# A change to a kernel

A Trainium2 kernel in Tile. Each change is traced through the code before it is run; then its result is given, and at the end why.

## The inputs

From the reference program:

~~~python
D_MODEL = 1024
BATCH = 1
SEQ = 256
DEPTH = 1
HGRN_HEADS = 8
HGRN_DK = D_MODEL // HGRN_HEADS
HGRN_DV = D_MODEL // HGRN_HEADS
HGRN_CHUNK = 64
MOBA_HEADS = 8
MOBA_HD = D_MODEL // MOBA_HEADS
MOBA_BLOCK = 256
MOBA_TOPK = 3
MOBA_QCHUNK = 16
ROPE_THETA = 10000.0
D_FF = ((8 * D_MODEL + 3 * 256 - 1) // (3 * 256)) * 256
N_PROJ = 2 * HGRN_HEADS * HGRN_DK + 2 * HGRN_HEADS * HGRN_DV + 3 * MOBA_HEADS * MOBA_HD + 2 * D_MODEL
DN_ALPHA = (2.0 * DEPTH) ** 0.25
DN_BETA = (8.0 * DEPTH) ** -0.25
LN_EPS = 1e-5
RMS_EPS = 1e-6
kernel_name = 'hybrid_hgrn2_moba_deepnorm'
_drawn_inputs = setup_inputs
def setup_inputs(seed: int = 0) -> dict:
    key = jax.random.key(seed)
    ks = jax.random.split(key, 16)
    def nrm(k, shape, scale):
        return jax.random.normal(k, shape, jnp.float32) * scale
    d_a = HGRN_HEADS * HGRN_DV
    d_b = MOBA_HEADS * MOBA_HD
    return {
        'x': nrm(ks[0], (BATCH, SEQ, D_MODEL), 1.0),
        'w_in': nrm(ks[1], (DEPTH, D_MODEL, N_PROJ), D_MODEL ** -0.5),
        'lb_logits': nrm(ks[2], (DEPTH + 1, HGRN_HEADS * HGRN_DK), 0.1),
        'hgrn_norm_w': 1.0 + nrm(ks[3], (DEPTH, d_a), 0.02),
        'w_branch_a': nrm(ks[4], (DEPTH, d_a, D_MODEL), d_a ** -0.5),
        'w_branch_b': nrm(ks[5], (DEPTH, d_b, D_MODEL), d_b ** -0.5),
        'b_gate': nrm(ks[6], (DEPTH, 2 * D_MODEL), 0.1),
        'w_out': nrm(ks[7], (DEPTH, D_MODEL, D_MODEL), D_MODEL ** -0.5 * DN_BETA),
        'ln1_w': 1.0 + nrm(ks[8], (DEPTH, D_MODEL), 0.02),
        'ln1_b': nrm(ks[9], (DEPTH, D_MODEL), 0.02),
        'w_ffn_in': nrm(ks[10], (DEPTH, D_MODEL, 2 * D_FF), D_MODEL ** -0.5),
        'w_ffn_down': nrm(ks[11], (DEPTH, D_FF, D_MODEL), D_FF ** -0.5 * DN_BETA),
        'ln2_w': 1.0 + nrm(ks[12], (DEPTH, D_MODEL), 0.02),
        'ln2_b': nrm(ks[13], (DEPTH, D_MODEL), 0.02),
    }
def setup_inputs(seed=0):
    import zlib
    import numpy as np
    out = dict(_drawn_inputs(seed))
    spreads = {}
    factors = {'lb_logits': 8.0,
     'hgrn_norm_w': 24.97,
     'b_gate': 7.994,
     'ln1_w': 2.88,
     'ln1_b': 2.726,
     'ln2_w': 24.012,
     'ln2_b': 22.881,
     'w_branch_b': 3.19}
    for name, (base, spread) in spreads.items():
        noise = np.random.default_rng([zlib.crc32(name.encode()), seed]).standard_normal(out[name].shape)
        drawn = base * np.exp(spread * noise) if base else spread * noise
        out[name] = jnp.asarray(drawn.astype(out[name].dtype))
    for name, factor in factors.items():
        out[name] = (out[name] * factor).astype(out[name].dtype)
    return out
~~~

## The kernel

This version passes the check below. Parts that the changes do not touch are left out, as marked.

~~~python
import math
from contextlib import ExitStack
import numpy as np
import concourse.bass as bass
import concourse.tile as tile
from concourse import mybir
from concourse._compat import with_exitstack
F32 = mybir.dt.float32
F32R = mybir.dt.float32r
U32 = mybir.dt.uint32
AF = mybir.ActivationFunctionType
ALU = mybir.AluOpType
PSUM = bass.MemoryType.PSUM
P = 128
T = 256
NT = T // P
D = 1024
KC = D // P
H = 8
FF = 2816
NF = FF // P
LEVELS = 7
ALPHA = 2.0 ** 0.25
LN_EPS = 1e-5
RMS_EPS = 1e-6
SCALE = P ** -0.5
NEG = -1e30
LOOKAHEAD = 3
WARM = 7 * [128] + [64]
FIRST = 256
EARLY = 4
HOLD_IN = 2
BLOCKS = 32
HQ_WIDE = 3
HOLD_DOWN = 3
SUMS = 2
ORDERED = 2
LAGS = (0,1,3,5)
DOWN = "SSPSTSTSPPP"
SUMS_AFTER = (8,12)
FAST = tuple(range(2, 2 + len(DOWN) - DOWN.count("P")))
PLAIN = tuple(q for q in range(NF // 2) if q not in FAST)
SEQUENCE = [PLAIN[DOWN[:i].count("P")] if s == "P" else FAST[i - DOWN[:i].count("P")] for i, s in enumerate(DOWN)]
AHEAD = [q for q, s in zip(SEQUENCE, DOWN) if s == "T"]
C_ID = 0
C_COS = C_ID + P
C_SIN = C_COS + T
C_CAUSAL = C_SIN + T
C_MASK = C_CAUSAL + 3 * P
C_END = C_MASK + LEVELS * P
ORDER = np.concatenate([np.arange(P), np.arange(T - 1, P - 1, -1)])
def shape_constants():
    c = np.zeros((P, C_END), np.float32)
    i = np.arange(P)
    c[:, C_ID:C_ID + P] = np.eye(P, dtype=np.float32)
    c[:, C_CAUSAL:C_CAUSAL + P] = np.where(i[None, :] <= i[:, None], 0.0, NEG)
    c[:, C_CAUSAL + 2 * P:C_MASK] = np.where(i[None, :] >= i[:, None], 0.0, NEG)
    half = P // 2
    inv = np.float32(10000.0) ** (-np.arange(half, dtype=np.float32) / np.float32(half))
    ang = np.arange(T, dtype=np.float32)[:, None] * inv.astype(np.float32)[None, :]
    cos = np.cos(ang.astype(np.float64)).astype(np.float32)[ORDER].T
    sin = np.sin(ang.astype(np.float64)).astype(np.float32)[ORDER].T
    c[:, C_COS:C_COS + T] = np.concatenate([cos, cos], 0)
    c[:, C_SIN:C_SIN + T] = np.concatenate([-sin, sin], 0)
    for l in range(LEVELS):
        n = 2 ** l
        b, r = i >> (l + 1), (i >> l) & 1
        m = (b[:, None, None, None] == np.arange(64 // n)[None, :, None, None]) & \
            (r[:, None, None, None] == np.arange(2)[None, None, :, None]) & np.ones((1, 1, 1, n), bool)
        c[:, C_MASK + l * P:C_MASK + (l + 1) * P] = m.reshape(P, P)
    return c
def plan():
    tiles = []
    def add(w, k0, kn, c0, n, held=False):
        tiles.append((w, k0, kn, c0 if isinstance(c0, tuple) else (c0,), n, held))
    def feat(w, c0, n):
        for c in range(c0, c0 + n, 256):
            add(w, 0, 8, c, 256)
    def tok(w, c0, n):
        for c in range(c0, c0 + n, 512):
            add(w, 0, 4, c, 512)
            add(w, 4, 4, c, 512)
# ... lines 83 to 104 left out
    for q in SEQUENCE:
        add("w_ffn_down", 2 * q, 2, 0, 1024)
    return tiles
@with_exitstack
def hybrid_layer_kernel(ctx: ExitStack, tc, x, xw, vecs, bias, wts, ln1_w, ln1_b, ln2_w, ln2_b, consts, out):
    nc = tc.nc
    pool = lambda name, bufs, **kw: ctx.enter_context(tc.tile_pool(name=name, bufs=bufs, **kw))
# ... lines 112 to 118 left out
    mm = pool("mm", 4, space=PSUM)
    aux = pool("aux", 4, space=PSUM)
    def slot(name, dt=F32):
        return big.tile([P, 2048], dt, tag="s8", name=name)
    def r32(ap):
        return ap.bitcast(F32)
    class Pair:
        def __init__(self, name):
            self.parts = [slot(f"{name}{i}", F32R).rearrange("p (k u t) -> p k u t", k=KC // 2, u=2)
                          for i in range(2)]
        def __getitem__(self, key):
            u, ks, ts = key
            if isinstance(ks, int):
                i, ks = divmod(ks, KC // 2)
            else:
                i, k0 = divmod(ks.start, KC // 2)
                ks = slice(k0, k0 + ks.stop - ks.start)
            return self.parts[i][:, ks, u, ts]
        def both(self, k):
            i, k = divmod(k, KC // 2)
            return self.parts[i][:, k, :, :]
        class Part:
            def __init__(self, pair, u):
                self.pair, self.u = pair, u
            def __getitem__(self, key):
                _, ks, ts = key
                return self.pair[self.u, ks, ts]
    loads = []
    tiles = plan()
    down = {t[1] // 2: i for i, t in enumerate(tiles) if t[0] == "w_ffn_down"}
    up = [t[3][0] // P for t in tiles]
    for i, (w, k0, k, _, _, held) in enumerate(tiles):
        fast = w == "w_ffn_down" and k0 // 2 in FAST
        loads += [(i, k, held, kind) for kind in (("corners", "sums") if fast else ("plain",))]
        if w == "w_ffn_in" and up[i] - NF in SUMS_AFTER:
            loads.append((down[AHEAD[SUMS_AFTER.index(up[i] - NF)]], 2, False, "ahead"))
# ... lines 155 to 159 left out
    spilled = {down[q]: dram.tile([P, 2048], F32, tag=f"sums{q}", name=f"spill{q}") for q in AHEAD}
    state = {"next": 0}
    def split(dst_h, dst_l, src):
        nc.scalar.copy(dst_h, src)
        nc.vector.tensor_sub(dst_l, src, r32(dst_h))
    def ks_of(pieces):
        at = np.cumsum((0,) + tuple(pieces))
        return [slice(int(a), int(b)) for a, b in zip(at[:-1], at[1:])]
    def stage(pieces=None, eng=nc.vector):
        i = state["next"]
        if i >= len(loads):
            return
        state["next"] += 1
        i, k, held, kind = loads[i]
        if kind != "plain":
            list(stage_fast(i, kind))
            return
        src = wts[i].rearrange("p (k c) -> p k c", k=k)
        view = lambda z: z.rearrange("p (k c) -> p k c", k=k)
        raw = view(wraw.tile([P, 2048], F32, tag="raw", name=f"raw{i}"))
        if held:
            h, l = view(slot(f"wh{i}", F32R)), view(slot(f"wl{i}", F32R))
        else:
            h = view(whi.tile([P, 2048], F32R, tag="h", name=f"wh{i}"))
            l = view(wlo.tile([P, 2048], F32R, tag="l", name=f"wl{i}"))
        if i in held_down:
            last_raw.append(raw)
        for ks in ks_of(pieces or (k,)):
            nc.sync.dma_start(raw[:, ks, :], src[:, ks, :])
            nc.scalar.copy(h[:, ks, :], raw[:, ks, :])
            yield
            eng.tensor_sub(l[:, ks, :], raw[:, ks, :], r32(h[:, ks, :]))
            yield
        ready.append((h, l))
    def stage_fast(i, kind):
        view = lambda z: z.rearrange("p (b c) -> p b c", b=4)
        def make_sums(b):
            y, z = corners[i] = [v.rearrange("p (b c) -> p b c", b=2) for v in (
                cst[:, C_COS:C_COS + D], cp.tile([P, D], F32, tag="mv1", name=f"sums{i}"))]
            nc.vector.tensor_sub(y, b[:, 1:3, :], b[:, 0:1, :].to_broadcast([P, 2, 512]))
            yield
            nc.vector.tensor_add(z[:, 0, :], b[:, 2, :], y[:, 0, :])
            nc.vector.tensor_sub(z[:, 1, :], b[:, 3, :], z[:, 0, :])
        raw = lambda: view(wraw.tile([P, 2048], F32, tag="raw", name=f"raw{kind}{i}"))
        if kind == "ahead":
# ... lines 205 to 207 left out
            for n, z in enumerate(corners.pop(i)):
                nc.gpsimd.dma_start(view(spilled[i])[:, 2 * n:2 * n + 2, :], z)
            return
        h = whi.tile([P, 2048], F32R, tag="h", name=f"wh{kind}{i}")
        l = wlo.tile([P, 2048], F32R, tag="l", name=f"wl{kind}{i}")
        if kind == "corners":
            b = raw()
            n = 1 if i in spilled else 0
            nc.sync.dma_start(b[:, n:4, :], view(wts[i])[:, n:4, :])
            sums = make_sums(b) if n == 0 else iter(())
            next(sums, None)
            h, l = view(h)[:, 0:3, :], view(l)[:, 0:3, :]
            nc.scalar.copy(h, b[:, 1:4, :])
            yield
            list(sums)
            nc.vector.tensor_sub(l, b[:, 1:4, :], r32(h))
            yield
        elif i in spilled:
            z = raw()
            nc.sync.dma_start(z, view(spilled[i]))
            h, l = view(h), view(l)
            nc.scalar.copy(h, z)
            yield
            nc.vector.tensor_sub(l, z, r32(h))
            yield
        else:
            h, l = view(h), view(l)
            for z, bs in zip(corners.pop(i), (slice(0, 2), slice(2, 4))):
                nc.scalar.copy(h[:, bs, :], z)
                yield
                nc.vector.tensor_sub(l[:, bs, :], z, r32(h[:, bs, :]))
                yield
        ready.append((h, l))
    def fetch(ahead=LOOKAHEAD):
        while state["next"] < len(loads) and len(ready) < 1 + ahead:
            list(stage())
        return ready.pop(0)
    def prefetch(n):
        for _ in range(n):
            list(stage())
    xp = Pair("xp")
    xTh, xTl = Pair.Part(xp, 0), Pair.Part(xp, 1)
    vec = cp.tile([P, 3 * H], F32, tag="vec", name="vec")
    cst = cp.tile([P, C_END], F32, tag="cst", name="cst")
# ... lines 252 to 254 left out
    sin = cst[:, C_SIN:C_SIN + T]
    masks = cst[:, C_MASK:C_END].bitcast(U32).rearrange("p (l t) -> p l t", l=LEVELS)
    ones = cp.tile([P, P], F32R, tag="ones", name="ones")
    half = cp.tile([P, 4], F32, tag="half", name="half")
    nw = vec[:, 16:24]
    lb = cp.tile([P, 2 * H], F32, tag="lb", name="lb")
    def lower_bounds():
        lbm = cp.tile([P, 4 * H], F32, tag="lbm", name="lbm")
        nc.vector.tensor_max(lbm[:, 0:H], vec[:, 0:H], vec[:, H:2 * H])
        nc.vector.tensor_sub(lbm[:, H:2 * H], vec[:, 0:H], lbm[:, 0:H])
        nc.vector.tensor_sub(lbm[:, 2 * H:3 * H], vec[:, H:2 * H], lbm[:, 0:H])
        lbe = cp.tile([P, 4 * H], F32, tag="lbe", name="lbe")
        nc.scalar.activation(lbe[:, 0:2 * H], lbm[:, H:3 * H], AF.Exp)
        nc.vector.tensor_add(lbe[:, 2 * H:3 * H], lbe[:, 0:H], lbe[:, H:2 * H])
        nc.vector.reciprocal(lbe[:, 3 * H:4 * H], lbe[:, 2 * H:3 * H])
        nc.vector.tensor_mul(lb[:, 0:H], lbe[:, 0:H], lbe[:, 3 * H:4 * H])
        nc.vector.tensor_scalar(lb[:, H:2 * H], lb[:, 0:H], -1.0, 1.0, op0=ALU.mult, op1=ALU.add)
    def feat_pair(name, ah=None, al=None):
        ah, al = (xTh, xTl) if ah is None else (ah, al)
        wh, wl = fetch()
        ps = mm.tile([P, 2, T], F32, tag="mm", name=name)
        for f in range(2):
            feat_steps(ps[:, f, :], wh, wl, f, ah, al, range(KC))
        return ps
    def wide_pair(name, a, p, tag, twos=0):
        wh, wl = fetch()
        pss = []
        for f in range(2):
            ps = p.tile([P, 2, T], F32, tag=tag, name=f"{name}{f}")
            wcol = slice(f * P, (f + 1) * P)
            n = twos if f == 0 else 0
            for ks in [(k, k + 1) for k in range(0, 2 * n, 2)] + [(k,) for k in range(2 * n, KC)]:
                for k in ks:
# ... lines 288 to 291 left out
            pss.append(ps)
        return pss
    def feat_steps(ps, wh, wl, f, ah, al, ks, k0=0):
        wcol = slice(f * P, (f + 1) * P)
        for k in ks:
            kk = k0 + k
            nc.tensor.matmul(ps, wh[:, k, wcol], ah[:, kk, :], start=(kk == 0), stop=False)
            nc.tensor.matmul(ps, wh[:, k, wcol], al[:, kk, :], start=False, stop=False)
            nc.tensor.matmul(ps, wl[:, k, wcol], ah[:, kk, :], start=False, stop=(kk == KC - 1))
    def feat_first(pss, k, wh, wl):
        kk = k % 2
        for fs in [(0, 1), range(2, 8)] if k == 0 else [range(8)]:
            for f in fs:
                wcol, ps, first = slice(f * P, (f + 1) * P), pss[f], k == 0
                if k < 2:
                    nc.tensor.matmul(ps[:, 0, :], wh[:, kk, wcol], xTh[:, k, :], start=first, stop=False)
                    nc.tensor.matmul(ps[:, 1, :], wh[:, kk, wcol], xTl[:, k, :], start=False, stop=False)
                else:
                    nc.tensor.matmul(ps, wh[:, kk, wcol], xp.both(k), start=False, stop=False)
            for f in fs:
                wcol = slice(f * P, (f + 1) * P)
                nc.tensor.matmul(pss[f][:, 0, :], wl[:, kk, wcol], xTh[:, k, :], start=False, stop=False)
    def feat_last(pss, wh, wl):
        for f, ps in enumerate(pss):
            wcol = slice(f * P, (f + 1) * P)
            last = (KC - 2, KC - 1)
            for ks in (last,) if f == 0 else [(k,) for k in last]:
                for k in ks:
                    nc.tensor.matmul(ps, wh[:, k % 2, wcol], xp.both(k), start=False, stop=False)
                for k in ks:
                    nc.tensor.matmul(ps[:, 0, :], wl[:, k % 2, wcol], xTh[:, k, :], start=False,
                                     stop=(k == KC - 1))
    def tok_chunk(name, evac, ah=None, al=None):
        ah, al = (xTh, xTl) if ah is None else (ah, al)
        pss = [mm.tile([P, 512], F32, tag="mm", name=f"{name}_{t}") for t in range(NT)]
        for q in range(2):
            wh, wl = fetch()
            for t in range(NT):
                ts = slice(t * P, (t + 1) * P)
                for k in range(4):
                    kk = 4 * q + k
                    nc.tensor.matmul(pss[t], ah[:, kk, ts], wh[:, k, :], start=(kk == 0), stop=False)
                    nc.tensor.matmul(pss[t], al[:, kk, ts], wh[:, k, :], start=False, stop=False)
                    nc.tensor.matmul(pss[t], ah[:, kk, ts], wl[:, k, :], start=False, stop=(kk == KC - 1))
            if q == 1:
                for t in range(NT):
                    evac(t, pss[t])
            yield
    halves = lambda z: z.rearrange("p (u h t) -> p u h t", u=NT, h=H)
    Fg, Kt, Qg = halves(slot("Fg")), halves(slot("Kt")), halves(slot("Qg"))
    by_half = lambda ps: ps.rearrange("p (u t) -> p u t", u=NT)
    def add_parts(dst, ps):
        nc.scalar.copy(dst, by_half(ps[:, 1, :]))
        nc.vector.tensor_add(dst, by_half(ps[:, 0, :]), dst)
    def forget(h):
        nc.scalar.activation(Kt[:, :, h, :], Fg[:, :, h, :], AF.Sigmoid, scale=-1.0)
        nc.scalar.activation(Fg[:, :, h, :], Fg[:, :, h, :], AF.Sigmoid)
        nc.vector.tensor_scalar(Fg[:, :, h, :], Fg[:, :, h, :], lb[:, H + h:H + h + 1], lb[:, h:h + 1],
                                op0=ALU.mult, op1=ALU.add)
    ET = mybir.EngineType
    with tc.manual_schedule(engines={ET.PE, ET.DVE, ET.Activation}):
        first = [slot(f"xw{k}")[:, 0:T + D] for k in range(KC)]
        cuts = [[0, FIRST, D], [0, D // 2, D]] + [[0, D]] * (KC - 2)
        for k in range(KC):
            cut = [0] + [T + c for c in cuts[k][1:]]
            if k == 0:
                nc.scalar.dma_start(first[0][:, 0:T], xw[:, 0, 0:T])
                cut[0] = T
            for c0, c1 in zip(cut[:-1], cut[1:]):
                nc.sync.dma_start(first[k][:, c0:c1], xw[:, k, c0:c1])
        nc.sync.dma_start(vec, vecs)
        act = cp.tile([P, 2], F32, tag="act", name="act")
        one = nc.const_aps.tensor(1.0, [P, P], F32)
        nc.vector.memset(act, 0.0)
        nc.scalar.activation(act[:, 0:1], act[:, 1:2], AF.Exp)
        nc.scalar.copy(ones, one)
        warm = aux.tile([P, P], F32, tag="aux", name="warm")
        for n in WARM:
            nc.tensor.matmul(warm[:, 0:n], one, one[:, 0:n], start=True, stop=True)
        nc.vector.memset(half, -0.5)
        hf = [p.tile([P, NT, T], F32, tag=tag, name=f"hf{f}")
              for f, (p, tag) in enumerate([(mm, "mm")] * 4 + [(aux, "aux")] * 4)]
        for i in range(KC // 2):
            wh, wl = [p.tile([P, 2048], F32R, tag=tag, name=f"f{tag}{i}").rearrange("p (k c) -> p k c", k=2)
                      for p, tag in ((whi, "h"), (wlo, "l"))]
            for k in range(2 * i, 2 * i + 2):
                split(xTh[:, k, :], xTl[:, k, :], first[k][:, 0:T])
                for c0, c1 in zip(cuts[k][:-1], cuts[k][1:]):
                    split(wh[:, k % 2, c0:c1], wl[:, k % 2, c0:c1], first[k][:, T + c0:T + c1])
                if k < KC - 2:
                    feat_first(hf, k, wh, wl)
        feat_last(hf, wh, wl)
        lower_bounds()
        list(stage((4, 4)))
        add = lambda fs: [add_parts(Fg[:, :, f, :], hf[f]) for f in fs]
        add((0, 1))
        prefetch(1)
        add((2, 3))
        for f in range(4):
            forget(f)
        add(range(4, 8))
        for f in range(4, 8):
            forget(f)
    tc.keep_in_program_order(nc.sync.dma_start(cst, consts))
    for j in range(4):
        sg = sm.tile([P, 2, T], F32, tag="sg", name=f"sgq{j}")
        sgs = [by_half(sg[:, f, :]) for f in range(2)]
        if j < HQ_WIDE:
            for f, ps in enumerate(wide_pair(f"hq{j}", xp, mm, "mm")):
                z = Qg[:, :, 2 * j + f, :]
                add_parts(z, ps)
                nc.scalar.activation(sgs[f], z, AF.Sigmoid)
            qs = [Qg[:, :, 2 * j + f, :] for f in range(2)]
        else:
            ps = feat_pair(f"hq{j}")
            nc.scalar.activation(sg, ps, AF.Sigmoid)
            qs = [by_half(ps[:, f, :]) for f in range(2)]
        for f in range(2):
            h = 2 * j + f
            nc.vector.scalar_tensor_tensor(Qg[:, :, h, :], qs[f], lb[:, H + h:H + h + 1], sgs[f],
                                           op0=ALU.mult, op1=ALU.mult)
    hv = slot("hv").rearrange("p (t d) -> p t d", t=NT)
    hgs = slot("hgs").rearrange("p (t d) -> p t d", t=NT)
    yah = slot("yah", F32R).rearrange("p (h t) -> p h t", h=H)
    yal = slot("yal", F32R).rearrange("p (h t) -> p h t", h=H)
    def free_view(ap, offset, dims):
        return bass.AP(ap.tensor, ap.offset + offset, [ap.ap[0]] + dims)
    def earlier(z, n, h0=0, nh=H):
        return free_view(z, h0 * P, [[P, nh], [2 * n, 64 // n], [H * P + n, NT], [1, n]])
    def later(z, n, h0=0, nh=H):
        return free_view(z, h0 * P + n, [[P, nh], [2 * n, 64 // n], [H * P - n, NT], [1, n]])
    def hgrn_steps():
        Qt, SD = halves(slot("Qt")), halves(slot("SD"))
        Tt = slot("Tt")
        nc.vector.tensor_mul(Qt, Qg, Fg)
        up, down = slice(0, P // 2), slice(P // 2, P)
        kq, half_sum, kqp = slot("kq"), slot("hs"), slot("kqp", F32R)
        def fold(dst, src, cols, a, b):
            s = half_sum[a, cols]
            nc.scalar.copy(s, src[b, :])
            nc.vector.tensor_add(s, src[a, :], s)
            nc.scalar.copy(dst[a, :], s)
            nc.vector.tensor_sub(dst[b, :], s, r32(dst[a, :]))
        flat = lambda z: z.rearrange("p u h t -> p (u h t)")
        nc.vector.tensor_mul(kq, flat(Kt), flat(Qg))
        fold(kqp, kq, slice(0, 2048), up, down)
        yield
        for g in range(4):
            ps = aux.tile([P, 4, P], F32, tag="aux", name=f"sd{g}")
            cs = slice(g * 512, (g + 1) * 512)
            row = ps.rearrange("p h t -> p (h t)")
            nc.tensor.matmul(row, ones, kqp[:, cs], start=True, stop=True)
            nc.vector.tensor_tensor(SD[:, g // 2, 4 * (g % 2):4 * (g % 2) + 4, :], ps,
                                    ident[:, None, :].to_broadcast([P, 4, P]), op=ALU.mult)
        yield
        tot, size = Fg, NT * H * P
        off = 0
        for l in range(LEVELS):
            n = 2 ** l
            nb = 64 // n
            flat = lambda z: z.rearrange("p h b u i -> p (h b) u i")
            if l == 0:
                pr = klp.tile([P, H * P], F32, tag="kl", name="pr")
                prp = slot("prp", F32R)[:, 0:H * P]
                nc.vector.tensor_mul(pr.rearrange("p (a u i) -> p a u i", u=NT, i=n),
                                     flat(later(Qt, n)), flat(earlier(Kt, n)))
                fold(prp, pr, slice(0, H * P), down, up)
            else:
                KL = klp.tile([P, H, P], F32, tag="kl", name=f"kl{l}")
                nc.scalar.copy(KL.rearrange("p h (b u i) -> p h b u i", u=NT, i=n), earlier(Kt, n))
            for g in range(2):
                ps = aux.tile([P, 4, P], F32, tag="aux", name=f"sc{l}_{g}")
                if l == 0:
                    row, cs = ps.rearrange("p h t -> p (h t)"), slice(g * 512, (g + 1) * 512)
                    nc.tensor.matmul(row, ones, prp[:, cs], start=True, stop=True)
                for a in range(4 if l > 0 else 0):
                    h = 4 * g + a
                    nc.tensor.matmul(ps[:, a, :], KL[:, h, :], later(Qt, n, h, 1), start=True, stop=True)
                if n >= BLOCKS:
                    for b in range(nb):
                        for u in range(NT):
                            r0 = (2 * b + u) * n
                            c0 = 2 * b * n + (1 - u) * n
                            rows = slice(r0, r0 + n)
                            nc.scalar.copy(SD[rows, u, 4 * g:4 * g + 4, c0:c0 + n], ps[rows, :, r0:r0 + n])
                    continue
                m = masks[:, l, :].rearrange("p (b u i) -> p b u i", u=NT, i=n)
                nc.vector.copy_predicated(later(SD, n, 4 * g, 4),
                                          m[:, None, :, :, :].to_broadcast([P, 4, nb, NT, n]),
                                          ps.rearrange("p a (b u i) -> p a b u i", u=NT, i=n))
            first = free_view(tot, 0, [[2, H * nb], [size // NT + 1, NT], [0, n]])
            second = free_view(tot, 1, [[2, H * nb], [size // NT - 1, NT], [0, n]])
            nc.vector.tensor_mul(flat(later(Qt, n)), flat(later(Qt, n)), first)
            nc.vector.tensor_mul(flat(earlier(Kt, n)), flat(earlier(Kt, n)), second)
            if l < LEVELS - 1:
                nxt = Tt[:, off:off + size // 2]
                nc.vector.tensor_mul(nxt, free_view(tot, 0, [[2, size // 2]]), free_view(tot, 1, [[2, size // 2]]))
                off += size // 2
                tot, size = nxt, size // 2
            yield
        SL = klp.tile([P, H, P], F32, tag="kl", name="SL")
        for g in range(2):
            ps = aux.tile([P, 4, P], F32, tag="aux", name=f"sc7_{g}")
            for a in range(4):
                nc.tensor.matmul(ps[:, a, :], Kt[:, 0, 4 * g + a, :], Qt[:, 1, 4 * g + a, :], start=True, stop=True)
            nc.scalar.copy(SL[:, 4 * g:4 * g + 4, :], ps)
        yield
        on = slot("on").rearrange("p (t d) -> p t d", t=NT)
        for g in range(2):
            for u in range(NT):
                ps = aux.tile([P, 4, P], F32, tag="aux", name=f"o{g}{u}")
                for a in range(4):
                    h = 4 * g + a
                    hd = slice(h * P, (h + 1) * P)
                    if u == 1:
                        nc.tensor.matmul(ps[:, a, :], SL[:, h, :], hv[:, 0, hd], start=True, stop=False)
                    nc.tensor.matmul(ps[:, a, :], SD[:, u, h, :], hv[:, u, hd], start=(u == 0), stop=True)
                sq = sm.tile([P, 4, P], F32, tag="sg", name=f"sq{g}{u}")
                nc.scalar.activation(sq, ps, AF.Square)
                st = sm.tile([P, 12], F32, tag="ost", name=f"ost{g}{u}")
                nc.vector.reduce_sum(st[:, 0:4], sq, axis=mybir.AxisListType.X)
                nc.vector.tensor_scalar(st[:, 4:8], st[:, 0:4], 1.0 / P, RMS_EPS, op0=ALU.mult, op1=ALU.add)
                nc.gpsimd.tensor_tensor(st[:, 8:12], st[:, 4:8], half, op=ALU.pow)
                for a in range(4):
                    hd = slice((4 * g + a) * P, (4 * g + a + 1) * P)
                    nc.vector.scalar_tensor_tensor(on[:, u, hd], ps[:, a, :], st[:, 8 + a:9 + a], hgs[:, u, hd],
                                                   op0=ALU.mult, op1=ALU.mult)
            yield
            for j in range(2):
                h0 = 4 * g + 2 * j
                pt = aux.tile([P, 2, T], F32, tag="aux", name=f"ot{g}{j}")
                for a in range(2):
                    for u in range(NT):
                        hd = slice((h0 + a) * P, (h0 + a + 1) * P)
                        nc.tensor.transpose(pt[:, a, u * P:(u + 1) * P], on[:, u, hd], ident)
                for a in range(2):
                    h = h0 + a
                    nc.scalar.activation(yah[:, h, :], pt[:, a, :], AF.Copy, scale=nw[:, h:h + 1])
                    nc.vector.scalar_tensor_tensor(yal[:, h, :], pt[:, a, :], nw[:, h:h + 1], r32(yah[:, h, :]),
                                                   op0=ALU.mult, op1=ALU.subtract)
        yield
    class Steps:
        def __init__(self):
            self.gens = []
        def step(self, n=1):
            for _ in range(n):
                while self.gens:
                    try:
                        next(self.gens[0])
                        break
                    except StopIteration:
                        self.gens.pop(0)
        def drain(self):
            while self.gens:
                self.step()
    side = Steps()
    side.gens.append(hgrn_steps())
    side.step()
    for c in range(2):
        for _ in tok_chunk(f"hi{c}", lambda t, ps: nc.scalar.copy(hv[:, t, c * 512:(c + 1) * 512], ps)):
            pass
    for c in range(2):
        cs = slice(c * 512, (c + 1) * 512)
        for q, _ in enumerate(tok_chunk(f"hg{c}", lambda t, ps: nc.scalar.activation(hgs[:, t, cs], ps, AF.Silu))):
            side.step(2 if c == 0 and q == 0 else 1)
    mv = slot("mv", F32R)
    mvh, mvl = mv[:, 0:D], mv[:, D:2 * D]
    mv1 = cp.tile([P, D], F32, tag="mv1", name="mv1")
    def values(c):
        cs = slice(c * 512, (c + 1) * 512)
        def evac(t, ps):
            if t == 0:
                split(mvh[:, cs], mvl[:, cs], ps)
            else:
                nc.scalar.copy(mv1[:, cs], ps)
        for _ in tok_chunk(f"mv{c}", evac):
            side.step()
    values(0)
    def gates(name, b0, late=False):
        bgr = cp.tile([P, D], F32, tag="bgr", name=f"b{name}")
        tc.keep_in_program_order(nc.sync.dma_start(bgr, bias[:, b0:b0 + D]))
        g = slot(name).rearrange("p (t d) -> p t d", t=NT)
        for c in range(2):
            cs = slice(c * 512, (c + 1) * 512)
            def evac(t, ps):
                nc.vector.tensor_add(g[:, t, cs], ps, bgr[:, cs])
                if not late:
                    nc.scalar.activation(g[:, t, cs], g[:, t, cs], AF.Sigmoid)
            for _ in tok_chunk(f"{name}{c}", evac):
                side.step()
        return g
    gb = gates("gb", D)
    qT = slot("qT").rearrange("p (h t) -> p h t", h=H)
    kT = slot("kT").rearrange("p (h t) -> p h t", h=H)
    ybh = slot("ybh", F32R).rearrange("p (h t) -> p h t", h=H)
    ybl = slot("ybl", F32R).rearrange("p (h t) -> p h t", h=H)
    def rope_pair(nm, dst, j):
        if j == 0:
            ps = feat_pair(f"m{nm}{j}")
        else:
            ps = sm.tile([P, 2, T], F32, tag="sg", name=f"z{nm}{j}")
            for f, parts in enumerate(wide_pair(f"m{nm}{j}", xp, mm, "mm", int(nm == "k" or j > 1))):
                nc.scalar.copy(ps[:, f, :], parts[:, 1, :])
                nc.vector.tensor_add(ps[:, f, :], parts[:, 0, :], ps[:, f, :])
        hs = slice(2 * j, 2 * j + 2)
        bc = lambda z: z[:, None, :].to_broadcast([P, 2, T])
        tmp = sm.tile([P, 2, T], F32, tag="sg", name=f"rt{nm}{j}")
        nc.scalar.copy(tmp[0:64], ps[64:P])
        nc.scalar.copy(tmp[64:P], ps[0:64])
        nc.vector.tensor_mul(dst[:, hs, :], ps, bc(cos))
        nc.gpsimd.tensor_mul(tmp, tmp, bc(sin))
        nc.gpsimd.tensor_add(dst[:, hs, :], dst[:, hs, :], tmp)
    def moba_head(h, keys):
        kh, kl = [keys[:, 2 * (h % 2) + z, :] for z in range(2)]
        qh, ql = [sm.tile([P, P], F32R, tag=f"q{z}", name=f"q{z}{h}") for z in "hl"]
# ... lines 607 to 609 left out
        ps = aux.tile([P, 3 * P], F32, tag="aux", name=f"s{h}")
        nc.tensor.matmul(ps[:, 0:P], qT[:, h, 0:P], kT[:, h, 0:P], start=True, stop=True)
        nc.tensor.matmul(ps[:, P:3 * P], qh, kh, start=True, stop=False)
        nc.tensor.matmul(ps[:, P:3 * P], qh, kl, start=False, stop=False)
        nc.tensor.matmul(ps[:, P:3 * P], ql, kh, start=False, stop=True)
        s = sm.tile([P, 3 * P], F32, tag="ms", name=f"ms{h}")
        st = sm.tile([P, 8], F32, tag="st", name=f"st{h}")
        nc.vector.tensor_tensor(s, ps, causal, op=ALU.add)
        nc.vector.reduce_max(st[:, 0:1], s[:, 0:P], axis=mybir.AxisListType.X)
        nc.vector.reduce_max(st[:, 1:2], s[:, P:3 * P], axis=mybir.AxisListType.X)
        nc.vector.tensor_scalar(st[:, 2:4], st[:, 0:2], -SCALE, None, op0=ALU.mult)
        p = s
        nc.scalar.activation(p[:, 0:P], s[:, 0:P], AF.Exp, bias=st[:, 2:3], scale=SCALE, accum_out=st[:, 4:5])
        nc.scalar.activation(p[:, P:3 * P], s[:, P:3 * P], AF.Exp, bias=st[:, 3:4], scale=SCALE, accum_out=st[:, 5:6])
        nc.vector.reciprocal(st[:, 6:8], st[:, 4:6])
        nc.vector.tensor_scalar(p[:, 0:P], p[:, 0:P], st[:, 6:7], None, op0=ALU.mult)
        nc.vector.tensor_scalar(p[:, P:3 * P], p[:, P:3 * P], st[:, 7:8], None, op0=ALU.mult)
        yield
        pt = aux.tile([P, 3 * P], F32, tag="aux", name=f"pt{h}")
        for b in range(3):
            nc.tensor.transpose(pt[:, b * P:(b + 1) * P], p[:, b * P:(b + 1) * P], ident)
        pTh = sm.tile([P, T], F32R, tag="pTh", name=f"pTh{h}")
        pTl = sm.tile([P, T], F32R, tag="pTl", name=f"pTl{h}")
        p1 = sm.tile([P, P], F32, tag="pT", name=f"p1{h}")
        split(pTh, pTl, pt[:, 0:T])
        nc.scalar.copy(p1, pt[:, T:3 * P])
        yield
        hd = slice(h * P, (h + 1) * P)
        po = aux.tile([P, T], F32, tag="aux", name=f"po{h}")
        nc.tensor.matmul(po, mvh[:, hd], pTh, start=True, stop=False)
        nc.tensor.matmul(po, mvl[:, hd], pTh, start=False, stop=False)
        nc.tensor.matmul(po[:, P:T], mv1[:, hd], p1, start=False, stop=False)
        nc.tensor.matmul(po, mvh[:, hd], pTl, start=False, stop=True)
        split(ybh[:, h, :], ybl[:, h, :], po)
        yield
    def moba_heads(lags):
        keys = klp.tile([P, 4, T], F32R, tag="kl", name="keys")
        heads, n = [moba_head(h, keys) for h in range(H)], H
        for i in range(n + lags[-1]):
            for lag in lags[::-1]:
                if 0 <= i - lag < n:
                    next(heads[i - lag])
            yield
    for c in range(2):
# ... lines 654 to 660 left out
        if c == 0:
            side.gens.append(moba_heads(LAGS))
    ga = gates("ga", 0, late=True)
    side.step()
    nc.scalar.activation(ga, ga, AF.Sigmoid)
    for c in range(2):
        cs = slice(c * 512, (c + 1) * 512)
        for _ in tok_chunk(f"za{c}", lambda t, ps: nc.vector.tensor_mul(ga[:, t, cs], ps, ga[:, t, cs]), yah, yal):
# ... lines 669 to 672 left out
    def merge_transposed(c):
        for t in range(NT):
            pt = mm.tile([P, 4, P], F32, tag="mm", name=f"mt{c}{t}")
            for a in range(4):
                nc.tensor.transpose(pt[:, a, :], ga[:, t, c * 512 + a * P:c * 512 + (a + 1) * P], ident)
            ks, ts = slice(4 * c, 4 * c + 4), slice(t * P, (t + 1) * P)
            split(mTh[:, ks, ts], mTl[:, ks, ts], pt)
    def merge_chunk(c):
        cs = slice(c * 512, (c + 1) * 512)
        def merge(t, ps):
            nc.vector.tensor_mul(gb[:, t, cs], ps, gb[:, t, cs])
            nc.vector.tensor_add(ga[:, t, cs], ga[:, t, cs], gb[:, t, cs])
        return tok_chunk(f"zb{c}", merge, ybh, ybl)
    for _ in merge_chunk(0):
        pass
    def bcast(name, w, b):
        t = slot(name).rearrange("p (a d) -> p a d", a=2)
        nc.gpsimd.dma_start(t[:, 0, :], w[0].partition_broadcast(P))
        nc.gpsimd.dma_start(t[:, 1, :], b[0].partition_broadcast(P))
        return t
    def rows_pass(parts, lhs, t, tiles, ktot, first=0):
        ts = slice(t * P, (t + 1) * P)
        lh, ll = lhs
        for ps, n0 in parts:
            ns = slice(n0, n0 + ps.shape[1])
            for k0, wh, wl in tiles:
                for k in range(2):
                    kk = k0 + k
                    nc.tensor.matmul(ps, lh(kk)[:, ts], wh[:, k, ns], start=(kk == first), stop=False)
                    nc.tensor.matmul(ps, lh(kk)[:, ts], wl[:, k, ns], start=False, stop=False)
                    nc.tensor.matmul(ps, ll(kk)[:, ts], wh[:, k, ns], start=False, stop=(kk == ktot - 1))
    def layer_norm(name, t, parts, res, wb, r):
        stats = sm.tile([P, len(parts), 6], F32, tag="bst", name=f"{name}s{t}")
        for i, (ps, n0) in enumerate(parts):
# ... lines 707 to 709 left out
        ag = sm.tile([P, 4], F32, tag="bag", name=f"{name}a{t}")
        nc.vector.bn_aggr(ag[:, 0:2], stats)
        nc.vector.tensor_scalar(ag[:, 2:3], ag[:, 1:2], LN_EPS, None, op0=ALU.add)
        nc.gpsimd.tensor_tensor(ag[:, 3:4], ag[:, 2:3], half[:, 0:1], op=ALU.pow)
        halves = [slice(0, 512), slice(512, D)]
# ... lines 715 to 720 left out
    def row_parts(name, widths, n0=0):
        parts = []
        for i, (p, w) in enumerate(widths):
            parts.append((p.tile([P, w], F32, tag="aux" if p is aux else "mm", name=f"{name}{i}"), n0))
            n0 += w
        return parts
    xr = slot("xr").rearrange("p (t d) -> p t d", t=NT)
    nc.gpsimd.dma_start(xr, x.rearrange("(t p) d -> p t d", p=P))
# ... lines 729 to 734 left out
    def fast_parts(i):
        if i == 0:
            tiles = [klp.tile([P, H * P], F32R, tag="kl", name="ash"), cp.tile([P, D], F32R, tag="bgr", name="asl")]
        else:
            both = slot(f"as{i}", F32R)
            tiles = [both[:, 0:1024], both[:, 1024:2048]]
        return [z[:, 0:7 * P].rearrange("p (b t) -> p b t", b=7) for z in tiles]
    act_fast = {}
    def norm1(t):
        layer_norm("n1", t, pss[t], xr[:, t, :], wb1, x1[:, t, :])
    def norm1_transpose(t):
        ts = slice(t * P, (t + 1) * P)
        for g in range(2):
            ps = mm.tile([P, 4, P], F32, tag="mm", name=f"x1t{t}{g}")
            for a in range(4):
                k = 4 * g + a
                nc.tensor.transpose(ps[:, a, :], x1[:, t, k * P:(k + 1) * P], ident)
            ks = slice(4 * g, 4 * g + 4)
            split(x1p[0, ks, ts], x1p[1, ks, ts], ps)
    class FfnEarly:
        def __init__(self, t, i, tiles):
            self.t, self.i, self.j, self.tiles = t, i, 2 * i, tiles
            self.ts = slice(t * P, (t + 1) * P)
            self.ps = mm.tile([P, 2, 256], F32, tag="mm", name=f"fe{self.j}{t}")
        def product(self, q):
            (wh, wl), ps, ts = self.tiles[2 * self.i + q], self.ps, self.ts
            for k in range(4):
                kk = 4 * q + k
                nc.tensor.matmul(ps, x1p[0, kk, ts], wh[:, k, :], start=(kk == 0), stop=False)
                nc.tensor.matmul(ps, x1p[1, kk, ts], wh[:, k, :], start=False, stop=False)
                nc.tensor.matmul(ps, x1p[0, kk, ts], wl[:, k, :], start=False, stop=(kk == KC - 1))
        def silu(self):
            self.sg = sm.tile([P, 256], F32, tag="sg", name=f"se{self.j}{self.t}")
            nc.scalar.activation(self.sg, self.ps[:, 0, :], AF.Silu)
            nc.vector.tensor_mul(self.sg, self.sg, self.ps[:, 1, :])
        def transpose(self):
            pt = aux.tile([P, 2, P], F32, tag="aux", name=f"fet{self.j}{self.t}")
            for a in range(2):
                nc.tensor.transpose(pt[:, a, :], self.sg[:, a * P:(a + 1) * P], ident)
            a = act_plain[self.j // 2]
            split(a[:, 0, :, self.ts], a[:, 1, :, self.ts], pt)
    lhs = (lambda kk: mTh[:, kk, :], lambda kk: mTl[:, kk, :])
    pss = [row_parts(f"wo{t}", [(aux, 512)] * 2) for t in range(NT)]
    with tc.manual_schedule(engines={ET.PE, ET.DVE, ET.Activation}):
        for q, _ in enumerate(merge_chunk(1)):
# ... lines 780 to 823 left out
    def ffn_step(j):
        q = j // 2
        z = room[:, q % 2]
        gate, up = [z[:, b:b + 4, :].rearrange("p (f t) c -> p f (t c)", f=2) for b in (0, 4)]
        for nm, p, tag, s in [("g", mm, "mm", gate), ("u", aux, "aux", up)]:
            for f, ps in enumerate(wide_pair(f"f{nm}{j}", x1p, p, tag)):
                nc.scalar.copy(s[:, f, :], ps[:, 1, :])
                nc.vector.tensor_add(s[:, f, :], ps[:, 0, :], s[:, f, :])
            if nm == "g":
                nc.scalar.activation(s, s, AF.Silu)
        nc.vector.tensor_mul(gate, gate, up)
        if q in PLAIN:
            split(act_plain[q][:, 0], act_plain[q][:, 1], gate)
            return
        nc.vector.tensor_add(z[:, 4, :], z[:, 0, :], z[:, 2, :])
        nc.vector.tensor_sub(z[:, 5, :], z[:, 4, :], z[:, 1, :])
# ... lines 840 to 845 left out
    with tc.manual_schedule(engines={ET.PE, ET.DVE, ET.Activation}):
# ... lines 847 to 849 left out
        bank = lambda p, n: p.tile([P, 512], F32, tag="aux" if p is aux else "mm", name=n)
        p2, p4, p1, p5 = [bank(mm, f"wp{i}") for i in (2, 4, 1, 5)]
        p7, p3, wd0, p6 = [bank(aux, f"wp{i}") for i in (7, 3, 0, 6)]
        shared = (p1, p5, p6, p7)
        lhs = (lambda kk: act_plain[kk // 2][:, 0, kk % 2, :], lambda kk: act_plain[kk // 2][:, 1, kk % 2, :])
# ... lines 855 to 859 left out
        def fast(q):
            ah, al = act_fast[q]
            for products in [((p1, 0, 0), (p2, 2, 2), (p3, 6, 1)),
                             ((p4, 1, 3), (p5, 3, 0), (p6, 4, 2), (p7, 5, 1))]:
                wh, wl = fetch()
                for ps, a, b in products:
                    stop = q == FAST[-1] and (ps in shared or ps is p2)
                    nc.tensor.matmul(ps, ah[:, a, :], wh[:, b, :], start=(q == begins[id(ps)]), stop=False)
                    nc.tensor.matmul(ps, ah[:, a, :], wl[:, b, :], start=False, stop=False)
                    nc.tensor.matmul(ps, al[:, a, :], wh[:, b, :], start=False, stop=stop)
        def into_residual():
            u = slot("u").rearrange("p (b c) -> p b c", b=4)
            first, second = slice(0, 512), slice(512, D)
            res = lambda t, ns, z: nc.vector.scalar_tensor_tensor(x1[:, t, ns], x1[:, t, ns], ALPHA, z,
                                                                  op0=ALU.mult, op1=ALU.add)
            nc.scalar.copy(u[:, 0, :], p1)
            res(1, second, p1)
            nc.vector.tensor_add(u[:, 1, :], p6, u[:, 0, :])
# ... lines 878 to 884 left out
        for i, q in enumerate(SEQUENCE):
            if q in FAST:
                fast(q)
                if q == FAST[-1]:
                    into_residual()
                continue
            tile_q = [(2 * q,) + fetch()]
            if i < len(SEQUENCE) - HOLD_DOWN:
                for part in late:
                    rows_pass([part], lhs, 1, tile_q, first=2 * begins[id(part[0])], **ends)
            else:
                held += tile_q
            for part in early:
                rows_pass([part], lhs, 0, tile_q, first=2 * begins[id(part[0])], **ends)
        y = slot("y").rearrange("p (t d) -> p t d", t=NT)
        z, spare = [slot("z")[:, i:i + D] for i in (0, D)]
# ... lines 901 to 905 left out
        sums = sm.tile([P, 2 * HOLD_DOWN], F32, tag="bst", name="wsum")
        for i, (raw, (k0, wh, wl)) in enumerate(zip(last_raw, held)):
# ... lines 908 to 910 left out
            for k in range(2):
                nc.scalar.activation(spare[:, 0:512], raw[:, k, 512:D], AF.Copy, accum_out=sums[:, 2 * i + k:2 * i + k + 1])
            c = sums[:, 2 * i:2 * i + 2].unsqueeze(2).to_broadcast([P, 2, SUMS])
            nc.scalar.copy(eh[:, :, D - 768:], c)
            nc.gpsimd.tensor_tensor(el[:, :, D - 768:], c, r32(eh[:, :, D - 768:]), op=ALU.subtract)
            edges.append((k0, eh, el))
        def total(dst, t, ns, ps, st):
            nc.vector.scalar_tensor_tensor(dst, x1[:, t, ns], 1.0, ps, op0=ALU.mult, op1=ALU.add, accum_out=st)
        def centred(dst, src, ns, neg):
            nc.vector.scalar_tensor_tensor(dst[:, ns], src, neg, wb2[:, 0, ns], op0=ALU.add, op1=ALU.mult)
        def squares(src, ns, bias, st):
            nc.scalar.activation(spare[:, ns], src, AF.Square, bias=bias, scale=D ** -0.5, accum_out=st)
        def scaled(dst, src, ns, rstd, t):
            nc.vector.scalar_tensor_tensor(dst[:, ns], src[:, ns], rstd, wb2[:, 1, ns], op0=ALU.mult, op1=ALU.add)
            nc.sync.dma_start(out[t * P:(t + 1) * P, ns], dst[:, ns])
        st, sv = [sm.tile([P, 12], F32, tag="n2", name=f"n2sum{t}") for t in range(NT)]
        col = lambda z, i: z[:, i:i + 1]
        edge = p1[:, 0:width]
        more = aux.tile([P, 256], F32, tag="aux", name="more")
        r = y[:, 1, :]
        total(r[:, last], 1, last, p2[:, 256:512], col(sv, 8))
        total(r[:, quarter], 1, quarter, p2[:, 0:256], col(sv, 9))
        rows_pass([(p3, 0)], lhs, 1, held[0:1], first=None, **ends)
        opened = held[0][1][:, 0, 0:width]
        nc.tensor.matmul(edge, ones, opened, start=True, stop=False)
        nc.tensor.matmul(more, ones, opened[:, 0:256], start=True, stop=False)
        nc.scalar.copy(edge[:, 0:256], r[:, last])
        nc.scalar.copy(edge[:, 256:], nc.const_aps.tensor(0.0, [P, SUMS], F32))
        nc.scalar.copy(more, r[:, quarter])
        rows_pass([(p3, 0)], lhs, 1, held[1:], first=None, **ends)
        rows_pass([(edge, 0)], lhs, 1, edges, first=None, **ends)
        rows_pass([(more, 512)], lhs, 1, held, first=None, **ends)
        r = y[:, 0, :]
        for i, (ns, ps) in enumerate(zip(halves, (wd0, p4))):
# ... lines 945 to 974 left out
_INS = ['x', 'xw', 'vecs', 'bias', 'wts', 'ln1_w', 'ln1_b', 'ln2_w', 'ln2_b', 'consts']
def kernel(**inputs):
# ... lines 977 to 986 left out
    given['wts'] = np.stack([
        np.concatenate([given[w][0][k0 * P:(k0 + kn) * P, c:c + n] for c in c0], 1)
        .reshape(kn, P, -1).transpose(1, 0, 2).reshape(P, -1)
        for w, k0, kn, c0, n, _ in plan()])
    nc = _bacc.Bacc("TRN2", target_bir_lowering=False, num_devices=1, dynamic_dma_scratch_size=4096)
    arrays, args = {}, []
    for name in _INS:
        a = np.ascontiguousarray(given[name])
        arrays[f"in_{name}_dram"] = a
        args.append(nc.dram_tensor(f"in_{name}_dram", a.shape, mybir.dt.from_np(a.dtype), kind="ExternalInput").ap())
    args.append(nc.dram_tensor("out_0_dram", (T, D), F32, kind="ExternalOutput").ap())
    with tile.TileContext(nc, schedule_with_timeline_sim=True) as tc:
        hybrid_layer_kernel(tc, *args)
    r = _run(nc, [arrays], core_ids=[0])
    got = np.empty((1, T, D), np.float32)
    got[0, ORDER] = r.results[0]["out_0_dram"]
    return got
~~~

## The check

Each version is built for the chip and then run in the instruction-level simulator with its race detector on. The run must end, and the outputs must be finite and agree with the reference within bounds. A version can fail by a data race, a semaphore race, a deadlock, NaN or inf, wrong values, a read of memory that it has not written, or a refusal by the build. The simulator fills memory that was never written with NaN and refuses most reads of bytes that still belong to an earlier tile. Tile gives a tile its slot at its first write; tiles of one tag take their slots in the order in which the code first writes them, while other ready work may be reordered; a deadlock over slots is found when the kernel is built.

## Change 1, to the kernel above

~~~diff
--- before.py
+++ after.py
@@ -420,6 +420,10 @@
         return free_view(z, h0 * P, [[P, nh], [2 * n, 64 // n], [H * P + n, NT], [1, n]])
     def later(z, n, h0=0, nh=H):
         return free_view(z, h0 * P + n, [[P, nh], [2 * n, 64 // n], [H * P - n, NT], [1, n]])
+    def later_half(z, n, h, c):
+        if n == 64:
+            return free_view(z, h * P + n + c * (H * P - n), [[1, n]])
+        return free_view(z, h * P + n + c * 64, [[2 * n, 32 // n], [H * P - n, NT], [1, n]])
     def hgrn_steps():
         Qt, SD = halves(slot("Qt")), halves(slot("SD"))
         Tt = slot("Tt")
@@ -459,26 +463,36 @@
             else:
                 KL = klp.tile([P, H, P], F32, tag="kl", name=f"kl{l}")
                 nc.scalar.copy(KL.rearrange("p h (b u i) -> p h b u i", u=NT, i=n), earlier(Kt, n))
-            for g in range(2):
-                ps = aux.tile([P, 4, P], F32, tag="aux", name=f"sc{l}_{g}")
-                if l == 0:
+            m = masks[:, l, :]
+            if l == 0:
+                for g in range(2):
+                    ps = aux.tile([P, 4, P], F32, tag="aux", name=f"sc{l}_{g}")
                     row, cs = ps.rearrange("p h t -> p (h t)"), slice(g * 512, (g + 1) * 512)
                     nc.tensor.matmul(row, ones, prp[:, cs], start=True, stop=True)
-                for a in range(4 if l > 0 else 0):
-                    h = 4 * g + a
-                    nc.tensor.matmul(ps[:, a, :], KL[:, h, :], later(Qt, n, h, 1), start=True, stop=True)
+                    nc.vector.copy_predicated(later(SD, n, 4 * g, 4),
+                                              m.rearrange("p (b u i) -> p b u i", u=NT, i=n)[:, None, :, :, :]
+                                              .to_broadcast([P, 4, nb, NT, n]),
+                                              ps.rearrange("p a (b u i) -> p a b u i", u=NT, i=n))
+            else:
+                ps = aux.tile([P, H, 64], F32, tag="aux", name=f"sc{l}")
+                for h in range(H):
+                    for c in range(2):
+                        own = slice(c * 64, (c + 1) * 64)
+                        nc.tensor.matmul(ps[own, h, :], KL[:, h, own], later_half(Qt, n, h, c),
+                                         start=True, stop=True)
                 if n >= BLOCKS:
                     for b in range(nb):
                         for u in range(NT):
                             r0 = (2 * b + u) * n
                             c0 = 2 * b * n + (1 - u) * n
                             rows = slice(r0, r0 + n)
-                            nc.scalar.copy(SD[rows, u, 4 * g:4 * g + 4, c0:c0 + n], ps[rows, :, r0:r0 + n])
-                    continue
-                m = masks[:, l, :].rearrange("p (b u i) -> p b u i", u=NT, i=n)
-                nc.vector.copy_predicated(later(SD, n, 4 * g, 4),
-                                          m[:, None, :, :, :].to_broadcast([P, 4, nb, NT, n]),
-                                          ps.rearrange("p a (b u i) -> p a b u i", u=NT, i=n))
+                            nc.scalar.copy(SD[rows, u, :, c0:c0 + n], ps[rows, :, r0 % 64:r0 % 64 + n])
+                else:
+                    part = [[2 * n, 32 // n], [n, NT], [1, n]]
+                    nc.vector.copy_predicated(
+                        free_view(SD, n, [[P, H], [64, 2], [2 * n, 32 // n], [H * P - n, NT], [1, n]]),
+                        free_view(m, 0, [[0, H], [64, 2]] + part),
+                        free_view(ps, 0, [[64, H], [0, 2]] + part))
             first = free_view(tot, 0, [[2, H * nb], [size // NT + 1, NT], [0, n]])
             second = free_view(tot, 1, [[2, H * nb], [size // NT - 1, NT], [0, n]])
             nc.vector.tensor_mul(flat(later(Qt, n)), flat(later(Qt, n)), first)
~~~

### Trace

1. The diff, hunk by hunk.
- Hunk 1 adds `later_half(z, n, h, c)`, a view of `Qt` for head h and column half c, used as the moving operand.
- Hunk 2a hoists `m = masks[:, l, :]`; level 0 keeps its two `aux` tiles `sc0_g`, the `ones` matmul and the `copy_predicated`.
- Hunk 2b, levels 1 to 6: one `aux` tile `ps` of [P, 8, 64] replaces two of [P, 4, 128]; 16 matmuls write `ps[own, h, :]` from `KL[:, h, own]`.
- Hunk 2c, n >= 32: the ScalarE copies cover all 8 heads and read columns `r0 % 64`.
- Hunk 2d, n < 32: one `copy_predicated` with three hand-built views of `SD`, `m` and `ps`.

2. Level 0. With n = 1, nb = 64, the three operands are the same expressions as the removed lines, inside the same g loop. `m` is only rearranged later than before. The values are identical.

3. Does `later_half` select the right half of `later`? For one head `later` starts at `h*P + n` with dims [2n, 64/n], [H*P - n, 2], [1, n]; column index j = b·2n + u·n + i. Half c is j in [64c, 64c+64).
- n = 2: 32 blocks; half 1 begins at b = 16, offset 16·4 = 64, matching `c * 64`, with 32 // 2 = 16 blocks, 16·2·2 = 64 columns.
- n = 8: half 1 begins at b = 4, offset 64, 4 blocks.
- n = 32: half 1 is b = 1, offset 64, dims [64, 1], [992, 2], [1, 32], 64 columns.
- n = 64: one block, half c is u = c, offset `h*P + 64 + c*960`, 64 columns.
Largest address at n = 2, h = 7, c = 1: 896 + 2 + 64 + 15·4 + 1022 + 1 = 2045, below 2048. At n = 64: 896 + 64 + 960 + 63 = 1983. The selection agrees with the old view and stays inside the row.

4. Are only the diagonal 64×64 blocks needed? Output partition p is column p of `KL[:, h, :]`, and the mask keeps column j for p when `i >> (l + 1)` equals b and `(i >> l) & 1` equals u, that is p // n == j // n. As n divides 64, p and j lie in the same half. The dropped off-diagonal products were never read.

5. PSUM tile and flags. 8·64·4 = 2048 bytes, exactly one bank, and one `aux` slot a level instead of two, so slot demand falls. Trip h = 0, c = 0 writes partitions 0-63, columns 0-63; c = 1 writes partitions 64-127, same columns; h = 7 writes columns 448-511. After 16 matmuls every byte is written. Each has `start=True, stop=True`; by the Trainium skill, page "PSUM — Partial Sum Buffer", a first matmul clears bits and not data, and different column tiles may use one bank on disjoint partitions. All matmuls contract over 128 rows from partition 0, so no second row tile exists. Output starts 0 and 64 are valid tile positions. Operands are fp32 as before, and the moving pattern has 3 free dims (1 at n = 64) where the old one had 4. No fault in the products.

6. Ordering. Writers of `KL` and `Qt` are unchanged: `nc.scalar.copy(KL...)`, `nc.vector.tensor_mul(Qt, Qg, Fg)` and the previous levels' `tensor_mul(flat(later(Qt, n)), ...)`. `hgrn_steps` is advanced by `side.step()`, and the dependencies come from tile accesses: the readers of `ps` follow its 16 writes, and the later update of `Qt` follows the matmul reads. The diff removes no explicit wait. Each level's `ps` is read by one engine only, ScalarE for n >= 32, VectorE below that, so two readers never share the bank.

7. ScalarE copies. n = 32: (b, u) = (0,0) gives r0 = 0, c0 = 32, columns 0-31; (0,1) r0 = 32, c0 = 0, columns 32-63; (1,0) r0 = 64, c0 = 96, columns 0-31; (1,1) r0 = 96, c0 = 64, columns 32-63. n = 64: r0 = 0, c0 = 64 and r0 = 64, c0 = 0, columns 0-63 both times. The old column r0 maps to r0 − 64c in half c, which is `r0 % 64`. Shapes are [n, 8, n] on both sides, starts at 0, 32, 64, 96. These lines reproduce the old copies.

8. Values of the new `copy_predicated`. Element (h, c, b, u, i):
- destination `n + 128h + 64c + 2n·b + (1024 − n)u + i`, equal to `later(SD, n)` with block c·(32/n) + b;
- mask `64c + 2n·b + n·u + i`, column j of the level's mask;
- source `64h + 2n·b + n·u + i`, repeated over c by step 0.
On partition p in half c', the source holds the product with column 64c' + (j mod 64). The mask is set only when p // n == j // n, which forces c = c', so the written value is right. Bounds at n = 2: destination 2045, mask 127, source 448 + 63 = 511. At n = 16: destination 16 + 896 + 64 + 32 + 1008 + 15 = 2031. As arithmetic the instruction is correct.

9. Legality of those operands. `free_view` prepends the partition dim, so each view has six dims, five of them free; the passing call used `[P, 4, nb, NT, n]`, four free. The Trainium skill, page "SBUF — State Buffer", states that an engine operand is a start address with step and count pairs in a 4-D tensor layout, copied as written by code generation. Five free dims as written exceed that.
Could merging neighbouring dims bring them within four? First use is l = 1, n = 2.
- Destination [128,8], [64,2], [4,16], [1022,2], [1,2]: 128 = 64·2 and 64 = 4·16, so it folds to [4,256], [1022,2], [1,2].
- Mask [0,8], [64,2], [4,16], [2,2], [1,2]: folds to [0,8], [1,128].
- Source [64,8], [0,2], [4,16], [2,2], [1,2]: folds to [64,8], [0,2], [1,64].
Each operand alone folds to three dims or fewer. With one shared shape, however, every boundary is blocked by some operand: h|c by the mask (0 against 128) and the source, c|b by the source (0 against 64), b|u by the destination (4 against 2044), u|i by the destination (1022 against 2). No count is 1 for n = 2, 4, 8, 16 (32 // 16 = 2). A common shape keeps five free dims. Whether the builder folds operands separately, the Trainium skill does not say. The passing code flattens by hand with `flat = lambda z: z.rearrange("p h b u i -> p (h b) u i")` before its `tensor_mul` calls, which points to a dim limit that the author must respect, though `copy_predicated` took four there unflattened.

10. Weighing. Steps 2 to 8 find correct indices, a fully written bank and no unordered access. The one open point is step 9: the printed lines hand VectorE three operands with five free dims against a four-dim encoding, at l = 1, on every schedule and at build time, ahead of any simulation. If the operands were folded one by one the version would compute the right result, so a pass remains possible. The forecast is a refusal by the build at the new `copy_predicated`.

Verdict before the run: the build refuses it (chance of passing: 36 in 100).

### Result

The version passed the check. It also gave the right result on a Trainium2 chip.

## Why change 1 passed

A near version read memory that it had not written, or went out of bounds:

~~~text
RuntimeError: Attempt to read data for psum tensor sc1_0_845 (id: 29) accessed memory that's potentially conflicting with
  - sd2_789 (line 444, id: 25)
~~~

From that version to this one:

~~~diff
--- before.py
+++ after.py
@@ -464,14 +464,20 @@
                 KL = klp.tile([P, H, P], F32, tag="kl", name=f"kl{l}")
                 nc.scalar.copy(KL.rearrange("p h (b u i) -> p h b u i", u=NT, i=n), earlier(Kt, n))
-            for g in range(2):
-                ps = aux.tile([P, 4, P], F32, tag="aux", name=f"sc{l}_{g}")
-                if l == 0:
+            m = masks[:, l, :]
+            if l == 0:
+                for g in range(2):
+                    ps = aux.tile([P, 4, P], F32, tag="aux", name=f"sc{l}_{g}")
                     row, cs = ps.rearrange("p h t -> p (h t)"), slice(g * 512, (g + 1) * 512)
                     nc.tensor.matmul(row, ones, prp[:, cs], start=True, stop=True)
-                for a in range(4 if l > 0 else 0):
-                    h = 4 * g + a
+                    nc.vector.copy_predicated(later(SD, n, 4 * g, 4),
+                                              m.rearrange("p (b u i) -> p b u i", u=NT, i=n)[:, None, :, :, :]
+                                              .to_broadcast([P, 4, nb, NT, n]),
+                                              ps.rearrange("p a (b u i) -> p a b u i", u=NT, i=n))
+            else:
+                ps = aux.tile([P, H, 64], F32, tag="aux", name=f"sc{l}")
+                for h in range(H):
                     for c in range(2):
                         own = slice(c * 64, (c + 1) * 64)
-                        nc.tensor.matmul(ps[own, a, own], KL[:, h, own], later_half(Qt, n, h, c),
+                        nc.tensor.matmul(ps[own, h, :], KL[:, h, own], later_half(Qt, n, h, c),
                                          start=True, stop=True)
                 if n >= BLOCKS:
@@ -481,10 +487,11 @@
                             c0 = 2 * b * n + (1 - u) * n
                             rows = slice(r0, r0 + n)
-                            nc.scalar.copy(SD[rows, u, 4 * g:4 * g + 4, c0:c0 + n], ps[rows, :, r0:r0 + n])
-                    continue
-                m = masks[:, l, :].rearrange("p (b u i) -> p b u i", u=NT, i=n)
-                nc.vector.copy_predicated(later(SD, n, 4 * g, 4),
-                                          m[:, None, :, :, :].to_broadcast([P, 4, nb, NT, n]),
-                                          ps.rearrange("p a (b u i) -> p a b u i", u=NT, i=n))
+                            nc.scalar.copy(SD[rows, u, :, c0:c0 + n], ps[rows, :, r0 % 64:r0 % 64 + n])
+                else:
+                    part = [[2 * n, 32 // n], [n, NT], [1, n]]
+                    nc.vector.copy_predicated(
+                        free_view(SD, n, [[P, H], [64, 2], [2 * n, 32 // n], [H * P - n, NT], [1, n]]),
+                        free_view(m, 0, [[0, H], [64, 2]] + part),
+                        free_view(ps, 0, [[64, H], [0, 2]] + part))
             first = free_view(tot, 0, [[2, H * nb], [size // NT + 1, NT], [0, n]])
             second = free_view(tot, 1, [[2, H * nb], [size // NT - 1, NT], [0, n]])
~~~

The riskiest access is the VectorE read of the score bank at the levels below `BLOCKS`, because `copy_predicated` reads its whole source pattern whatever the mask keeps. In the near version `nc.tensor.matmul(ps[own, a, own], ...)` wrote only the two diagonal 64×64 blocks of each head in a [P, 4, P] tile, while `ps.rearrange("p a (b u i) -> p a b u i", u=NT, i=n)` read all 128 columns on every partition. Half of those bytes still belonged to the slot's earlier tile, which is the message: a read of `sc1_0_845` conflicting with `sd2_789`. The rule is the simulator's, stated in the check: such a read is refused.

The kernel before the change escaped it because `ps[:, a, :]` was written in full. This version escapes it with `ps = aux.tile([P, H, 64], ...)` and `ps[own, h, :]`: 16 matmuls cover 128 partitions × 512 columns, one 2048-byte bank. The source `free_view(ps, 0, [[64, H], [0, 2]] + part)` rereads those written columns through step 0, and the mask drops the copy for the other half. On a chip the near version's stale values would likely have been masked out too; not run.

The trace in hindsight. Step 9 went wrong: "Five free dims as written exceed that", hardened in step 10 to a refusal "on every schedule and at build time". It applied the 4-D layout of the Trainium skill, page "SBUF — State Buffer", to the Python views, although that page describes the encoded operand. Step 9's own folds gave each operand three dims or fewer: [4,256], [1022,2], [1,2]; [0,8], [1,128]; [64,8], [0,2], [1,64]. It then rested the forecast on one shape shared by the three operands. The build accepted the call; per-operand folding is the likely mechanism, and no message shows it. The printed steps showed that each operand, taken alone, fits the encoding and walks 1024 elements in the same order. The indices and counts of steps 2 to 8 recount correctly, but step 4's "The dropped off-diagonal products were never read" is false for n < 32: the old `copy_predicated` read all 128 columns and the mask dropped only the copy, which is the trap that the near version fell into. Step 5 held the real reason: "After 16 matmuls every byte is written."

To carry over. When matmuls are narrowed to part of a PSUM tile, check that every byte in the reader's source pattern, masked or not, is written under that tile's name. A `copy_predicated` view with five free dims that folds to three or fewer per operand built and ran here, so fold each operand alone before forecasting a refusal.
